# A change to a kernel

A Trainium2 kernel in raw Bass. Each change is traced through the code before it is run; then its result is given, and at the end why.

## The inputs

From the reference program:

~~~python
D_MODEL = 2048
BATCH = 1
SEQ = 256
DEPTH = 1
GRID_W = 64
N_META = 16
EPS = 1e-6
NEG_INF = -1e30
NA_HEADS = 8
NA_HEAD_DIM = 128
NA_WIN_ROWS = 8
NA_WIN_COLS = 16
NA_COL_BLOCK = 16
NA_KEY_COLS = NA_COL_BLOCK + NA_WIN_COLS
MLA_HEADS = 8
MLA_Q_RANK = 512
MLA_KV_RANK = 256
MLA_NOPE_DIM = 128
MLA_ROPE_DIM = 64
MLA_V_DIM = 128
MLA_QK_DIM = MLA_NOPE_DIM + MLA_ROPE_DIM
ROPE_THETA = 10000.0
Q_BLOCK = 128
D_FF = 5632
CONV_W = 3
NA_WIDTH = NA_HEADS * NA_HEAD_DIM
MLA_WIDTH = MLA_HEADS * MLA_V_DIM
D_MIX = NA_WIDTH + MLA_WIDTH
IN_COLS = 3 * NA_WIDTH + MLA_Q_RANK + MLA_KV_RANK + MLA_ROPE_DIM
IN_SPLITS = [NA_WIDTH, 2 * NA_WIDTH, 3 * NA_WIDTH, 3 * NA_WIDTH + MLA_Q_RANK, 3 * NA_WIDTH + MLA_Q_RANK + MLA_KV_RANK]
HEAD_DIM = 128
MOBA_HEADS = 8
MOBA_BLOCK = 256
MOBA_TOPK = 3
MOBA_Q_CHUNK = 32
SB_HEADS = 8
SB_Q_BLOCK = 128
POOL_WINDOWS = (2, 4, 8, 16)
POOL_GROUPS = len(POOL_WINDOWS)
POOL_GROUP = 256
POOL_WIDTH = POOL_GROUP * POOL_GROUPS
N_BRANCH = 3
def setup_inputs(seed=0):
    out = dict(first_inputs(seed))
    for name, value in second_inputs(seed + 1).items():
        if name != "x":
            out[name + "_2"] = value
    return out
def setup_inputs(seed=0):
    import zlib
    import numpy as np
    out = dict(_drawn_inputs(seed))
    spreads = {}
    factors = {'conv_b': 8.0,
     'norm_mix_2': 6.208,
     'norm_ffn_2': 17.829,
     'pool_scale_2': 8.0,
     'norm_final_2': 7.919,
     'rel_bias_2': 4.884}
    for name, (base, spread) in spreads.items():
        noise = np.random.default_rng([zlib.crc32(name.encode()), seed]).standard_normal(out[name].shape)
        drawn = base * np.exp(spread * noise) if base else spread * noise
        out[name] = __import__('jax').numpy.asarray(drawn.astype(out[name].dtype))
    for name, factor in factors.items():
        out[name] = (out[name] * factor).astype(out[name].dtype)
    return out
~~~

## The kernel

This version passes the check below. Parts that the changes do not touch are left out, as marked.

~~~python
from contextlib import ExitStack
import numpy as np
import concourse.bass as bass
from concourse import mybir
F32 = mybir.dt.float32
F32R = mybir.dt.float32r
ACT = mybir.ActivationFunctionType
ALU = mybir.AluOpType
AX_X = mybir.AxisListType.X
P = 128
D = 2048
DB = D // P
META = 16
SEQ = 256
L = META + SEQ
Q0 = META - 2
NQ = L - Q0
# ... lines 18 to 25 left out
FF = 5632
FFB = FF // P
# ... lines 28 to 31 left out
NA_WIDE = 216
ROPE = 64
# ... lines 34 to 39 left out
GC = 512
# ... lines 41 to 43 left out
SQ = 32
AHEAD = 2
CD = DB // 2
CF = FFB // 2
CH = HEADS // 2
CC = DB // 4
VEC_SIZES = dict(mix_g=DB, ffn_g=DB, conv_w=3 * FFB, conv_b=FFB, cq_g=CQB, ckv_g=CKVB, na_q_g=1,
                 na_k_g=1, q_nope_g=1, q_rope_g=1, k_nope_g=1, k_rope_g=1, out_g=DB, mix2_g=DB,
                 ffn2_g=DB, pool_scale=HEADS)
VEC = {name: sum(list(VEC_SIZES.values())[:i]) for i, name in enumerate(VEC_SIZES)}
NVEC = sum(VEC_SIZES.values())
# ... lines 55 to 57 left out
    def past(self, chunks, groups):
        return At(self.n + chunks, self.g + groups)
class Turn:
    def __init__(self, at, i, chunks, groups):
        assert chunks % RING == 0
        self.first, self.i, self.chunks, self.groups = at, i, chunks, groups
def chunks_behind(at, j=0):
    return at.n + j if isinstance(at, At) else at.i * at.chunks + (at.first.n + j)
def groups_behind(at, per, j=0):
    return at.g * per + j if isinstance(at, At) else at.i * (at.groups * per) + (at.first.g * per + j)
def shifted(at, chunks, groups):
    if isinstance(at, At):
        return at.past(chunks, groups)
    return Turn(at.first.past(chunks, groups), at.i, at.chunks, at.groups)
# ... lines 72 to 77 left out
def build(nc, hT, wts, vecs, ident, ones, tril, triu, cos_sin, na_bias, relT, onehot,
# ... lines 79 to 82 left out
    with ExitStack() as ctx:
        def sb(name, shape, dt=F32):
            return ctx.enter_context(nc.sbuf_tensor(name, shape, dt))
        def sem(name):
            return ctx.enter_context(nc.semaphore(name))
# ... lines 88 to 90 left out
        xs = sb("xs", [P, 2, DB, L], F32R)
        xh, xl = xs[:, 0], xs[:, 1]
# ... lines 93 to 95 left out
        vec = sb("vec", [P, NVEC])
        ident_s = sb("ident_s", [P, P])
        ones_s = sb("ones_s", [P, P])
        rstd = sb("rstd", [P, L])
        rs_a = sb("rs_a", [P, L])
        rs_b = sb("rs_b", [P, L])
        ss = sb("ss", [P, L])
        small = sb("small", [P, 4, 3])
        quads = sb("quads", [P, 2, 4, L])
        quad_a, quad_b = quads[:, 0], quads[:, 1]
        eps_s = sb("eps_s", [P, 1])
        roots = sb("roots", [P, 2])
# ... lines 108 to 110 left out
        def at(name, offset, shape, dt=F32):
            return nc.alloc_sbuf_tensor_at(name, shape, dt, offset=arena + offset)
# ... lines 113 to 160 left out
        bias = at("bias", 26112, [P, 3, NA_WIDE])
        bias2 = at("bias2", T0 + 4352, [P, 2, SEQ])
        acts = at("acts", 0, [P, 2, FFB, SEQ], F32R)
        acth, actl = acts[:, 0], acts[:, 1]
# ... lines 165 to 178 left out
        triu_s = sb("triu_s", [P, P])
        invc = sb("invc", [P, 4, META])
        ycs = at("ycs", 24576, [P, 2, HEADS, SEQ], F32R)
        ych, ycl = ycs[:, 0], ycs[:, 1]
# ... lines 183 to 189 stand in the diff
        mh, ml = ms[:, 0], ms[:, 1]
        def over_x(name, offset, shape):
            return nc.alloc_sbuf_tensor_at(name, shape, F32, offset=x_base + 4 * offset)
        y = over_x("y", 0, [P, 2, D])
        gain_row = over_x("gain_row", 2 * D, [P, D])
# ... lines 195 to 198 left out
        acc = ctx.enter_context(nc.psum_tensor("acc", [P, 4, 512], F32))
        aux = ctx.enter_context(nc.psum_tensor("aux", [P, 4, 512], F32))
        cos_s, sin_s, kpe, kpe_sq = (tab[:, k, :] for k in range(4))
        kpe_g = quad_b[0:ROPE, 3, :]
        raw_landed = [sem(f"raw_landed{s}") for s in range(RING)]
        hi_ready, lo_ready = sem("hi_ready"), sem("lo_ready")
        chunk_used = sem("chunk_used")
        block_done = sem("block_done")
        bank_free = sem("bank_free")
        group_out = sem("group_out")
        vec_landed, consts_landed, eps_ready = sem("vec_landed"), sem("consts_landed"), sem("eps_ready")
        h_half_landed = sem("h_half_landed")
        h_landed = [sem(f"h_landed{q}") for q in range(4)]
        warm_ready = sem("warm_ready")
        cq_scaled = sem("cq_scaled")
        xh_ready = sem("xh_ready")
        sq_ready, sq_used = sem("sq_ready"), sem("sq_used")
        x_ready = sem("x_ready")
        ss_ready, ss_sum, rs_ready = sem("ss_ready"), sem("ss_sum"), sem("rs_ready")
# ... lines 218 to 224 stand in the diff
        tables_landed = sem("tables_landed")
        pool_step, pool_ready = sem("pool_step"), sem("pool_ready")
        tri_ready = sem("tri_ready")
        roots_stored, roots_landed = sem("roots_stored"), sem("roots_landed")
        yb_hi, yb_ready = sem("yb_hi"), sem("yb_ready")
        m_sum, m_hi, m_ready = sem("m_sum"), sem("m_hi"), sem("m_ready")
        last_sum, last_turned = sem("last_sum"), sem("last_turned")
        row_landed, y_squared, y_times_g = sem("row_landed"), sem("y_squared"), sem("y_times_g")
        root_out, out_act, out_dve, stored = sem("root_out"), sem("out_act"), sem("out_dve"), sem("stored")
        STEPS = ("sqn", "sq", "sqa", "vc", "sums", "rs", "qk", "rt", "rh", "rl", "vtp", "vt", "scores", "sx", "exp", "p", "pt", "ptc", "ptd", "pv", "out", "done")
        S = {k: {s: sem(f"{k}_{s}") for s in STEPS} for k in ("na", "mla", "moba")}
        SB = {s: sem(f"sb_{s}") for s in ("copy", "z", "zs", "ln", "sp", "sh", "sl", "cum", "u", "exp", "a", "pv", "out", "done")}
# ... lines 237 to 257 left out
        MLA = Att("mla", QR, QT, L, KR, float(MLA_QK) ** -0.5, sx, pt, vt, osq, small, ss)
# ... lines 259 to 267 left out
        AT_OUTA = AT_OUTB.past(4 * CH, 4)
        AT_FFN = AT_OUTA.past(4 * CH, 4)
# ... lines 270 to 277 left out
        AT_FFN2 = AT_OUT2.past(4 * CD, 4)
        AT_DOWN2 = AT_FFN2.past(11 * 2 * CD, 22)
        AT_END = AT_DOWN2.past(4 * CF, 4)
        WIDE_FFN = 4
        WIDE_DOWN = WIDE_FFN + 11
        WIDE_IN2 = WIDE_DOWN + 4
# ... lines 284 to 291 stand in the diff
        NA_DMAS = 1
        MOBA_TURNS = ((0, 4, False), (4, 6, True), (6, HEADS, False))
        MOBA_LOADS = 2 * (P // COPIES) * 16
# ... lines 295 to 304 left out
        def in_turn(ap):
            return ap.rearrange("p (s a) -> p a s", s=2)
        def halves(ap):
            return ap.rearrange("p (s a) -> p s a", s=2)
        def bank(ob, n, rows=slice(0, P), first=0):
# ... lines 310 to 369 left out
        def _(pool):
# ... lines 371 to 408 left out
            for g, w in enumerate(WINDOWS):
                u = qkvu[:, 6 * HEADS + 2 * g:6 * HEADS + 2 * g + 2, :]
                src, step = u, 1
                while step < w:
# ... lines 413 to 415 left out
                    src, step = dst, 2 * step
# ... lines 417 to 427 left out
        def _(act):
# ... lines 429 to 437 left out
            def high_parts(at, count, first=0):
                for j in range(first, count):
                    high_part(at, j)
# ... lines 441 to 454 left out
            def exponentials(a, hd):
                act.wait_ge(a.s["sx"], hd + 1)
                src, scale = (aux, a.scale) if a is MLA else (a.sx, 1.0)
                for t in range(a.tiles):
                    n = a.spans[t]
                    last = act.activation(a.sx[0:a.rows, t, 0:n], src[0:a.rows, t, 0:n], ACT.Exp,
                                          bias=a.small[0:a.rows, 0, t:t + 1], scale=scale,
# ... lines 462 to 479 left out
            def outputs(a, hd, dst, gain):
                act.wait_ge(a.s["pv"], hd + 1)
                scale = vec[:, bass.ds(hd + gain, 1)]
# ... lines 483 to 496 left out
            def mla_rope_squares(hd):
                act.activation(sqr[:], flat(qrope[:, bass.ds(hd, 1), :]), ACT.Square)
                act.activation(qg[:], flat(qrope[:, bass.ds(hd, 1), :]), ACT.Copy,
                               scale=vec[0:ROPE, VEC["q_rope_g"]:VEC["q_rope_g"] + 1]).then_inc(MLA.s["sq"], 1)
# ... lines 501 to 542 left out
            def latent(at, k0, blocks, gain, c0):
                act.wait_ge(bank_free, groups_behind(at, 4, 4 + 4))
                for k in range(blocks):
                    act.activation(lath[:, k0 + k, c0:L], quad_a[:, k, c0:L], ACT.Copy,
                                   scale=vec[:, gain + k:gain + k + 1])
# ... lines 548 to 627 left out
            act.wait_ge(ss_sum, 3)
            act.activation(osq_na[:], aux[:, 3, Q0:L], ACT.Ln, scale=1.0 / (HEADS * P), bias=eps_s[:, 0:1])
            act.drain()
            act.activation(rs_a[:, 0:2], osq_na[:, 0:2], ACT.Exp, scale=-0.5)
            act.activation(by_column(rs_a[:, 2:NQ]), in_columns(osq_na[:, 2:NQ]), ACT.Exp, scale=-0.5).then_inc(rs_ready, 1)
            residual(AT_OUTA, 0, "ffn_g", slice(Q0, L), slice(Q0, L), CH, 1)
            with act.Fori(1, 4) as i:
                residual(Turn(AT_OUTA, i, CH, 1), i * 4, "ffn_g", slice(Q0, L), slice(Q0, L), CH, i + 1)
            def norm_in_first_group(at, k, done=0):
# ... lines 637 to 656 stand in the diff
                             slice(0, SEQ), CF, i * 2 + (WIDE_DOWN + k + 1))
            act.preload_act_table_set(LN_EXP)
            norm_in_first_group(AT_IN2, 5, 2)
            with act.Fori(1, 4) as i:
                high_parts(Turn(AT_IN2, i, CD, 1), CD)
            def values_by_token(at, dst):
                act.wait_ge(block_done, groups_behind(at, 3, 1))
                for t in range(2):
                    if t == 1:
                        act.wait_ge(chunk_used, chunks_behind(at, CD))
                    act.activation(dst[:, :, t * P:(t + 1) * P].rearrange("p (s e) d -> p s e d", e=2), token_values(t),
                                   ACT.Copy, scale=roots[:, t:t + 1]).then_inc(bank_free, 2)
# ... lines 669 to 673 left out
            act.wait_ge(group_out, WIDE_IN2S)
            def moba_head(at, i, by_token):
# ... lines 676 to 678 left out
                for j in range(CD):
# ... lines 680 to 684 left out
                    elif j == 5:
                        act.wait_ge(MOBA.s["pv"], i + 1)
                        act.activation(flat(yah[:, bass.ds(i, 1), :]), aux[:, 3, 0:SEQ], ACT.Copy).then_inc(MOBA.s["out"], 1)
                if by_token:
                    values_by_token(at, qkvu[:, bass.ds(i * 4 + 3 * HEADS, 4), :])
# ... lines 690 to 702 stand in the diff
            act.activation(ones_r[:], ones_s[:], ACT.Copy)
            act.activation(tril_r[:], tril_s[:], ACT.Copy).then_inc(tri_ready, 1)
            with act.Fori(0, 4) as i:
                at = Turn(AT_MERGEA, i, CD + CH, 2)
                for j in range(CD + CH):
# ... lines 708 to 714 left out
                    if step == 0:
                        act.wait_ge(SB["zs"], hd + 1)
                        act.activation(sbl[:], sbz[:], ACT.Abs)
                        act.drain()
                        act.activation(sbl[:], sbl[:], ACT.Exp, scale=-1.0)
                        act.drain()
                        act.activation(sbl[:], sbl[:], ACT.Ln, bias=1.0).then_inc(SB["ln"], 1)
                    elif j in (3, CD + 2):
                        act.wait_ge(SB["u"], hd + 1)
                        act.activation(sbl[:], sbz[:], ACT.Exp).then_inc(SB["exp"], 1)
                    elif step == 5:
                        act.wait_ge(SB["pv"], hd + 1)
                        act.activation(flat(ych[:, bass.ds(hd, 1), :]), aux[:, 3, 0:SEQ], ACT.Copy).then_inc(SB["out"], 1)
# ... lines 728 to 746 left out
            for g in range(2):
                high_part(AT_MERGEB, g)
                act.wait_ge(chunk_used, AT_POOL.n + g + 1)
# ... lines 750 to 755 left out
            with act.Fori(0, 3) as i:
# ... lines 757 to 759 left out
                act.activation(mh[:, bass.ds(i * 4, 4), :], turned[:], ACT.Copy).then_inc(m_hi, 1)
# ... lines 761 to 763 left out
            for b in range(2):
                last = act.activation(mh[:, 12 + 2 * b:14 + 2 * b, :].rearrange("p e n -> p (e n)"), aux[:, b, 0:2 * SEQ], ACT.Copy)
            last.then_inc(m_hi, 1)
            residual(AT_OUT2, 0, "ffn2_g", slice(META, L), slice(0, SEQ), CD, WIDE_OUT2 + 1, 3)
            with act.Fori(1, 4) as i:
# ... lines 769 to 775 stand in the diff
                return act.activation(y_sq[:, t, :], y[:, t, k * GC:(k + 1) * GC], ACT.Square, accum_out=sq_sums[:, t, k:k + 1])
            for k in range(4):
                at = AT_DOWN2.past(k * CF, k)
                if k:
                    high_parts(at, 3)
# ... lines 781 to 787 stand in the diff
                    act.wait_ge(y_times_g, 3)
                act.drain()
                act.activation(y_root[:, t:t + 1], sq_sums[:, t, 3:4], ACT.Ln, scale=1.0 / D, bias=sums_3[:, t:t + 1])
                act.drain()
                act.activation(y_root[:, t:t + 1], y_root[:, t:t + 1], ACT.Exp, scale=-0.5).then_inc(root_out, 1)
                act.drain()
                for k in range(2):
                    yk = y[:, t, k * GC:(k + 1) * GC]
                    act.activation(yk, yk, ACT.Copy, scale=y_root[:, t:t + 1]).then_inc(out_act, 1)
        @block.vector
        def _(dve):
            def low_part(at, j):
                j += AHEAD
                dve.wait_ge(hi_ready, chunks_behind(at, j + 1))
                if is_rope_keys(at, j):
                    dve.tensor_tensor(kpe_w[:, :, ROPE:2 * ROPE], rope_keys(slot_of(at, j)),
                                      kpe_w[:, :, 0:ROPE].bitcast(F32), ALU.subtract).then_inc(lo_ready, 1)
                    return
                dve.tensor_tensor(wlo[:, slot_of(at, j), :], raw[:, slot_of(at, j), :],
                                  whi[:, slot_of(at, j), :].bitcast(F32), ALU.subtract).then_inc(lo_ready, 1)
            def low_parts(at, count, first=0):
                for j in range(first, count):
                    low_part(at, j)
            def wait_block(at, chunks, ob):
                if ob < 3:
                    dve.wait_ge(block_done, groups_behind(at, 3, ob + 1))
                else:
                    dve.wait_ge(chunk_used, chunks_behind(at, chunks))
            def times_rms(at, chunks, dst, cols, scale=None):
                scale = rstd if scale is None else scale
                n = cols.stop - cols.start
                for ob in range(4):
                    wait_block(at, chunks, ob)
                    dve.tensor_tensor(halves(dst(ob)), bank(ob, n), halves(scale[:, cols]), ALU.mult)\
                        .then_inc(bank_free, 1)
            def sum_parts(at, chunks, dst, ahead=None):
                for ob in range(4):
                    wait_block(at, chunks, ob)
                    dve.tensor_reduce(halves(flat(dst[:, ob:ob + 1, :])), both_parts(ob), AX_X, ALU.add)\
                        .then_inc(bank_free, 1)
                if ahead:
                    low_part(*ahead)
                dve.drain()
            def sums_times_rms(at, chunks, dst, ahead=None, root=0):
                sum_parts(at, chunks, dst, ahead)
                if root:
                    dve.wait_ge(rs_ready, root)
                dve.tensor_tensor(dst, dst, rstd[:, META:L].unsqueeze(1).to_broadcast([P, 4, SEQ]), ALU.mult)\
                    .then_inc(group_out, 1)
# ... lines 837 to 841 left out
            def residual(at, b0, chunks, gain, cols, dst_cols, xh0, sq0, scale=None, done=2):
                low_parts(at, chunks, done)
                n = cols.stop - cols.start
                following = shifted(at, chunks, 1)
# ... lines 846 to 896 left out
            def outputs(a, hd, hi, lo, gain):
                dve.wait_ge(a.s["out"], hd + 1)
                scale = vec[:, bass.ds(hd + gain, 1)]
# ... lines 900 to 907 left out
                dve.tensor_tensor(a.ss[:, Q0:L], a.ss[:, Q0:L], a.osq[:], ALU.add).then_inc(a.s["done"], 1)
# ... lines 909 to 960 left out
                dve.sem_inc(a.s["done"], 1)
# ... lines 962 to 1043 left out
            for j in range(6 * CD):
                hd, step = j // 6, j % 6
                na = hd - 4
                def evict_group():
                    if j % CD == CD - 1:
                        half, part = divmod(j // CD, 3)
                        c0 = 0 if part else Q0
# ... lines 1051 to 1108 left out
            for hd in range(4, HEADS):
                at = AT_OUTB.past((hd - 4) * CH, hd - 4)
                if hd == 4:
                    outputs(MLA, HEADS - 1, mixbh, mixbl, VEC["out_g"] + HEADS)
                    dve.drain()
                    dve.sem_inc(ss_ready, 1)
# ... lines 1115 to 1126 left out
                if hd == 4:
                    dve.wait_ge(rs_ready, 2)
                    dve.memset(ss[:], 0.0)
                dve.drain()
                for ob in range(4):
                    wait_block(at, CH, ob)
                    dve.tensor_tensor(halves(oq[:, ob, :]), bank(ob, NQ), halves(rs_b[:, 0:NQ]), ALU.mult).then_inc(bank_free, 1)
            outputs(NA, HEADS - 1, mixah, mixal, VEC["out_g"])
            add_to_h(HEADS - 1)
            dve.drain()
            dve.sem_inc(ss_ready, 1)
            low_parts(AT_OUTA, 2)
            dve.wait_ge(rs_ready, 3)
            residual(AT_OUTA, 0, CH, "ffn_g", slice(Q0, L), slice(Q0, L), lambda b: DB + b, 5, rs_a)
            with dve.Fori(1, 4) as i:
# ... lines 1142 to 1194 stand in the diff
                             slice(META, L), slice(0, SEQ), lambda b: i * 8 + (2 * DB + 4 * k + b), i * 2 + (9 + k))
            low_parts(AT_IN2, CD, 2)
            sums_times_rms(AT_IN2, CD, qkvu[:, 0:4, :], None, 5)
            dve.memset(ss[:], 0.0)
            with dve.Fori(1, 4) as i:
# ... lines 1200 to 1204 left out
            def moba_head(at, i, by_token):
                for j in range(CD):
# ... lines 1207 to 1211 left out
                    elif j == 5:
                        dve.wait_ge(MOBA.s["out"], i + 1)
                        dve.tensor_tensor(flat(yal[:, bass.ds(i, 1), :]), aux[:, 3, 0:SEQ],
                                          flat(yah[:, bass.ds(i, 1), :]).bitcast(F32), ALU.subtract)\
                            .then_inc(MOBA.s["done"], 1)
# ... lines 1217 to 1268 left out
            def turn_over(first, last):
                for n in range(first, last):
                    a, c = n // 4 * SQ, n % 4
                    rows = slice(c * SQ, (c + 1) * SQ)
                    done = dve.transpose(turned[rows].rearrange("p e (t n) -> p t e n", t=2)[:, :, :, a:a + SQ],
                                         gated[a:a + SQ].rearrange("p t (e c k) -> p t e c k", e=4, k=SQ)[:, :, :, c, :])
                return done
# ... lines 1276 to 1299 left out
            with dve.Fori(0, 3) as i:
                at = Turn(AT_MERGEB.past(CD + CH, 2), i, CD + CH, 2)
                dve.drain()
# ... lines 1303 to 1309 left out
                dve.tensor_tensor(ml[:, bass.ds(i * 4, 4), :], turned[:], mh[:, bass.ds(i * 4, 4), :].bitcast(F32),
                                  ALU.subtract).then_inc(m_ready, 1)
# ... lines 1312 to 1316 left out
            for b in range(2):
                last = dve.tensor_tensor(ml[:, 12 + 2 * b:14 + 2 * b, :].rearrange("p e n -> p (e n)"), aux[:, b, 0:2 * SEQ],
                                         mh[:, 12 + 2 * b:14 + 2 * b, :].rearrange("p e n -> p (e n)").bitcast(F32), ALU.subtract)
            last.then_inc(m_ready, 1)
            residual(AT_OUT2, 0, CD, "ffn2_g", slice(META, L), slice(0, SEQ), lambda b: 3 * DB + b, 13, done=3)
# ... lines 1322 to 1328 stand in the diff
                              h[c:c + SQ, 4 * k:4 * k + 4, META:L].rearrange("p e (t a i) -> p t e a i", t=2, i=SQ)[:, :, :, a, :])
            def add_product(k, t):
                at = AT_DOWN2.past(k * CF, k)
                if t == 0:
                    dve.wait_ge(block_done, groups_behind(at, 3, 1))
                else:
                    dve.wait_ge(chunk_used, chunks_behind(at, CF))
                yk = halves(y[:, t, k * GC:(k + 1) * GC])
                dve.tensor_tensor(yk, in_order(acc[:, 2 * t + k % 2, 0:GC]), yk, ALU.add).then_inc(bank_free, 2)
            def times_g(k):
                dve.wait_ge(y_squared, k + 1)
                yk = y[:, :, k * GC:(k + 1) * GC]
# ... lines 1341 to 1348 stand in the diff
                    if k and j == 19:
                        if k == 1:
                            dve.wait_ge(row_landed, 16)
# ... lines 1352 to 1359 stand in the diff
            for t in range(2):
                add_product(3, t)
                dve.wait_ge(root_out, t + 1)
# ... lines 1363 to 1367 left out
        def _(pe):
            def wide_chunk(at, j, chunks, x, x_hi, halfway=None):
                slot = slot_of(at, j)
                pe.wait_ge(lo_ready, chunks_behind(at, j + 1))
                for ob in range(4):
                    if halfway and ob == 2:
                        halfway()
                    if j == 0:
                        pe.wait_ge(bank_free, groups_behind(at, 4, ob + 1))
# ... lines 1377 to 1386 left out
                        else:
                            low()
                            last = high(False, True)
# ... lines 1390 to 1396 stand in the diff
                    if halfway and t == 1:
# ... lines 1398 to 1405 stand in the diff
                        kt = 2 * j + k
                        hi, lo = (weights_in_turn(w[:, slot, k * GC:(k + 1) * GC]) for w in (whi, wlo))
                        pe.matmul(dst, x[:, 0, kt, cols], hi, start=kt == 0, stop=False)
                        pe.matmul(dst, x[:, 1, kt, cols], hi, start=False, stop=False)
                        last = pe.matmul(dst, x[:, 0, kt, cols], lo, start=False, stop=kt == 2 * chunks - 1)
                    if j == chunks - 1 and t == 0:
                        last.then_inc(block_done, 3)
                last.then_inc(chunk_used, 1)
            def chunk(at, j, chunks, x_hi, x_lo, n, blocks=4, width=P, row=GC, per_chunk=2, halfway=None):
                slot = slot_of(at, j)
                pe.wait_ge(lo_ready, chunks_behind(at, j + 1))
                for ob in range(blocks):
                    if halfway and ob == 2:
                        halfway()
                    if j == 0:
                        pe.wait_ge(bank_free, groups_behind(at, 4, ob + 1))
# ... lines 1422 to 1429 left out
                    if j == chunks - 1 and ob < blocks - 1:
                        last.then_inc(block_done, 1 if ob < blocks - 2 else 5 - blocks)
                last.then_inc(chunk_used, 1)
            def group(at, chunks, *args, waits={}, **kwargs):
                for j in range(chunks):
                    if j in waits:
                        pe.wait_ge(*waits[j])
                    (wide_chunk if len(args) == 2 else chunk)(at, j, chunks, *args, **kwargs)
# ... lines 1438 to 1440 left out
            def norm_in_first_group(at, xs, x0):
                for j in range(CD):
                    if j % 2 == 0:
                        pe.wait_ge(x_ready, x0 + j // 2 + 1)
                    (wide_chunk if len(xs) == 2 else chunk)(at, j, CD, *xs)
                    if j == CD - 3:
                        token_sums(x_ready, x0 + 4)
# ... lines 1448 to 1454 left out
            def weigh_values(a, hd):
# ... lines 1456 to 1458 left out
                if a is NA:
                    def product(kt, q0, q1, start, stop):
# ... lines 1461 to 1477 left out
            def both(t, first=0):
                cols = slice(first, first + SEQ)
                return (lambda kt: t[:, :, kt, cols].rearrange("p k (s a) -> p k a s", s=2),
                        lambda kt: in_turn(t[:, 0, kt, cols]))
# ... lines 1482 to 1564 left out
            for j in range(6 * CD):
# ... lines 1566 to 1591 left out
                elif step == 5:
                    if na >= 0:
                        pe.wait_ge(NA.s["done"], na + 2)
# ... lines 1595 to 1597 left out
            for hd in range(4, HEADS):
# ... lines 1599 to 1603 left out
                for j in range(CH):
                    chunk(at, j, CH, xq(mixbh), xq(mixbl), NQ, halfway=finish_head if j == 3 else None)
                    if j == 0:
                        na_scores(hd)
                        pe.wait_ge(MLA.s["done"], HEADS + 1)
                    elif j == 1 and hd == 4:
                        token_sums(ss_ready, 1)
                    elif j == 2:
                        pe.wait_ge(rs_ready, 2)
                        na_values(hd)
                        transpose_probabilities(NA, hd)
            for j in range(CH):
                pe.wait_ge(NA.s["done"], 2 * j + 3)
                if j == 2:
                    token_sums(ss_ready, 2, ss_na)
# ... lines 1619 to 1638 stand in the diff
                group(Turn(AT_IN2, i, CD, 1), CD, *both(xs))
            for g in range(4, 6):
                for j in range(CD):
                    token_chunk(AT_IN2.past(g * CD, g), j, CD, xs)
            def moba_head(at, i, by_token):
                for j in range(CD):
# ... lines 1645 to 1648 left out
                    if j == 0:
                        pe.wait_ge(MOBA.s["qk"], i + 1)
                        pe.wait_ge(MOBA.s["done"], i + 1)
# ... lines 1652 to 1662 left out
            pe.wait_ge(MOBA.s["done"], HEADS + 1)
            pe.wait_ge(bank_free, 4 * AT_MERGEA.g + 2)
# ... lines 1665 to 1703 left out
            for g in range(2):
# ... lines 1705 to 1715 left out
                last.then_inc(chunk_used, 1)
            merge(AT_MERGEB, ybs, (yb_ready, 2))
            for j in range(CD):
                if j == 2:
                    pe.wait_ge(last_sum, 3)
                    for e in range(4):
                        for t in range(2):
                            last = pe.transpose(aux[:, e // 2, e % 2 * SEQ + t * P:e % 2 * SEQ + (t + 1) * P],
                                                gated[:, t, e * P:(e + 1) * P], ident_s[:])
                    last.then_inc(last_turned, 1)
                if j % 2 == 0:
                    pe.wait_ge(m_ready, j // 2 + 1)
# ... lines 1728 to 1734 stand in the diff
                cols = slice(t * P, (t + 1) * P)
                for n in range(2):
                    kt = 2 * j + n
                    hi, lo = (weights_in_turn(w[:, slot, n * GC:(n + 1) * GC]) for w in (whi, wlo))
                    pe.matmul(dst, acth[:, kt, cols], hi, start=kt == 0, stop=False)
                    pe.matmul(dst, actl[:, kt, cols], hi, start=False, stop=False)
                    last = pe.matmul(dst, acth[:, kt, cols], lo, start=False, stop=kt == 2 * CF - 1)
                if j == CF - 1 and t == 0:
                    last.then_inc(block_done, 3)
                elif t == 1:
                    last.then_inc(chunk_used, 1)
            for k in range(4):
                at = AT_DOWN2.past(k * CF, k)
                together = CF if k < 3 else CF - RING
                for j in range(together):
                    if k == 0 and j in (0, CF - 2):
                        pe.wait_ge(act_ready, 21 + (j > 0))
# ... lines 1752 to 1758 stand in the diff
                        pe.wait_ge(lo_ready, at.n + j + 1)
                        down_tile(at, k, j, t)
def _blocks(a, n):
    return np.ascontiguousarray(np.asarray(a).reshape(n, P).T)
def _chunks(w, c0, c1, rows=2, width=GC):
# ... lines 1764 to 1768 left out
def _rows_by_column(w):
    m = np.arange(GC)
    return w.reshape(-1, GC, w.shape[1])[:, m % 2 * (GC // 2) + m // 2].reshape(w.shape)
def _layout(inputs):
    f = {k: np.asarray(v) for k, v in inputs.items()}
    one = {k: f[k][0] for k in ("w_in", "w_q_up", "w_kv_up", "w_out", "w_gate", "w_up", "w_down", "w_in_2", "w_pool_2",
                                "w_br_a_2", "w_br_b_2", "w_br_c_2", "w_out_2", "w_gate_2", "w_up_2", "w_down_2")}
    stream = []
    def groups(w, lo=0, hi=None):
        for c in range(lo, w.shape[1] if hi is None else hi, GC):
            stream.append(_chunks(w, c, c + GC))
# ... lines 1780 to 1809 left out
    for b, name in ((2, "w_br_c_2"), (1, "w_br_b_2")):
        if b == 1:
            stream.append(wp.transpose(0, 3, 1, 2, 4).reshape(2, P, CE))
        for c in range(0, D, GC):
            groups(w2, gates + b * D + c, gates + b * D + c + GC)
            groups(one[name], c, c + GC)
    groups(_rows_by_column(one["w_out_2"]))
# ... lines 1817 to 1823 stand in the diff
        c = np.zeros((P, 1), np.float32)
        c[:n, 0] = a
        return c
    cols = dict(
        mix_g=_blocks(f["mix_norm_g"], DB), ffn_g=_blocks(f["ffn_norm_g"], DB),
        conv_w=_blocks(f["conv_w"], 3 * FFB), conv_b=_blocks(f["conv_b"], FFB),
# ... lines 1830 to 1877 left out
def kernel(**inputs):
# ... lines 1879 to 1883 left out
    for name in _ARGS:
        a = np.ascontiguousarray(given[name])
        arrays[f"in_{name}"] = a
        args.append(nc.dram_tensor(f"in_{name}", a.shape, F32, kind="ExternalInput").ap())
# ... lines 1888 to 1892 left out
~~~

## The check

Each version is built for the chip and then run in the instruction-level simulator with its race detector on. The run must end, and the outputs must be finite and agree with the reference within bounds. A version can fail by a data race, a semaphore race, a deadlock, NaN or inf, wrong values, a read of memory that it has not written, or a refusal by the build. The simulator fills memory that was never written with NaN and refuses most reads of bytes that still belong to an earlier tile. The race detector takes semaphore waits and drains, with what follows from them, as order. Queue order serves between TensorE's matmuls and transposes, except in the row-tile case below; on another engine it does not order a compute instruction's write after an earlier compute instruction's read, whatever the distance. It also counts as data races, when nothing orders them, two engines on one PSUM bank and 32-partition quadrant, reads included; two matmuls from different row tiles of one tiling mode into one bank and quadrant; and two Pool instructions in which different Q7 cores both read or both write the same 16 partitions, the cores being counted from each operand's start partition. A wait on an engine's compute instruction covers its earlier compute instructions. Most reads of SBUF or PSUM bytes last written under another tensor's name are refused, padding included.

## Change 1, to the kernel above

~~~diff
--- before.py
+++ after.py
@@ -183,7 +183,7 @@
         ybs = at("ybs", 40960, [P, 2, HEADS, SEQ], F32R)
         ybh, ybl = ybs[:, 0], ybs[:, 1]
         msum = at("msum", T0, [P, 4, 2, GC])
-        turned = at("turned", 0, [P, 4, SEQ])
+        turned = at("turned", 90496, [P, 4, SEQ])
         gate_s = spare[:, 0:2 * GC].rearrange("p (t c) -> p t c", t=2)
         gated = spare[:, 4 * L:4 * L + 2 * GC].rearrange("p (t c) -> p t c", t=2)
         ms = at("ms", T0 - 4 * DB * SEQ, [P, 2, DB, SEQ], F32R)
@@ -218,7 +218,7 @@
         lat_hi, lat_ready, lat_sum, lat_rs = sem("lat_hi"), sem("lat_ready"), sem("lat_sum"), sem("lat_rs")
         lat_added = sem("lat_added")
         silu_in, silu_out = sem("silu_in"), sem("silu_out")
-        act_hi, act_ready = sem("act_hi"), sem("act_ready")
+        act_hi, act_ready, act_turned = sem("act_hi"), sem("act_ready"), sem("act_turned")
         bias_landed, bias_free = sem("bias_landed"), sem("bias_free")
         dist_landed, dist_sum, dist_ready, dist_stored = (
             sem("dist_landed"), sem("dist_sum"), sem("dist_ready"), sem("dist_stored"))
@@ -284,8 +284,6 @@
         WIDE_IN2S = WIDE_IN2 + 4
         WIDE_MERGEA = WIDE_IN2S + 6
         WIDE_OUT2 = WIDE_MERGEA
-        WIDE_FFN2 = WIDE_OUT2 + 4
-        WIDE_DOWN2 = WIDE_FFN2 + 22
         assert nc.sbuf_base <= arena
         assert AT_END.n + RING == NCH
         NCONST = 3 * 16
@@ -637,20 +635,18 @@
                 high_parts(at, CD - 1, done)
                 inv_rms(rstd[:], aux[:, 3, 0:L], D, ss_sum, k, rs_ready)
                 high_part(at, CD - 1)
-            def ffn(start, turn0, k, before_silu, done, wide):
-                def turn(at, i, first):
-                    norm_in_first_group(at, k, first) if first else high_parts(at, CD, 2)
-                    high_parts(shifted(at, CD, 1), before_silu)
-                    act.wait_ge(silu_in, i + (turn0 + 1))
-                    act.activation(quad_b[:, :, 0:SEQ], quad_b[:, :, 0:SEQ], ACT.Silu).then_inc(silu_out, 1)
-                    high_parts(shifted(at, CD, 1), CD, before_silu)
-                    high_parts(shifted(at, 2 * CD, 2), 2)
-                    act.wait_ge(group_out, wide(i))
-                    act.activation(acth[:, bass.ds(i * 4, 4), :], quad_a[:, :, 0:SEQ], ACT.Copy).then_inc(act_hi, 1)
-                turn(start, 0, done)
-                with act.Fori(1, 11) as i:
-                    turn(Turn(start, i, 2 * CD, 2), i, 0)
-            ffn(AT_FFN, 0, 4, 3, 2, lambda i: i + (WIDE_FFN + 1))
+            def ffn_turn(at, i, first):
+                norm_in_first_group(at, 4, 2) if first else high_parts(at, CD, 2)
+                high_parts(shifted(at, CD, 1), 3)
+                act.wait_ge(silu_in, i + 1)
+                act.activation(quad_b[:, :, 0:SEQ], quad_b[:, :, 0:SEQ], ACT.Silu).then_inc(silu_out, 1)
+                high_parts(shifted(at, CD, 1), CD, 3)
+                high_parts(shifted(at, 2 * CD, 2), 2)
+                act.wait_ge(group_out, i + (WIDE_FFN + 1))
+                act.activation(acth[:, bass.ds(i * 4, 4), :], quad_a[:, :, 0:SEQ], ACT.Copy).then_inc(act_hi, 1)
+            ffn_turn(AT_FFN, 0, True)
+            with act.Fori(1, 11) as i:
+                ffn_turn(Turn(AT_FFN, i, 2 * CD, 2), i, False)
             with act.Fori(0, 2) as i:
                 for k in range(2):
                     residual(shifted(Turn(AT_DOWN, i, 2 * CF, 2), k * CF, k), i * 8 + 4 * k, "mix2_g", slice(META, L),
@@ -690,13 +686,13 @@
             for first, last, by_token in MOBA_TURNS:
                 with act.Fori(first, last) as i:
                     moba_head(Turn(AT_IN2S, i, CD, 1), i, by_token)
-            def gates_by_token(at):
+            def gates_by_token(at, func=ACT.Sigmoid):
                 act.wait_ge(bank_free, groups_behind(at, 4, 4))
                 act.wait_ge(block_done, groups_behind(at, 3, 1))
                 for t in range(2):
                     if t == 1:
                         act.wait_ge(chunk_used, chunks_behind(at, CD))
-                    act.activation(gate_s[:, t, :], acc[:, t, 0:GC], ACT.Sigmoid, scale=roots[:, t:t + 1])\
+                    act.activation(gate_s[:, t, :], acc[:, t, 0:GC], func, scale=roots[:, t:t + 1])\
                         .then_inc(bank_free, 2)
             act.wait_ge(MOBA.s["done"], HEADS + 1)
             act.wait_ge(tables_landed, 48)
@@ -769,7 +765,27 @@
                 residual(Turn(AT_OUT2, i, CD, 1), i * 4, "ffn2_g", slice(META, L), slice(0, SEQ), CD,
                          i + (WIDE_OUT2 + 1))
             act.preload_act_table_set(LN_EXP)
-            ffn(AT_FFN2, 11, 6, 1, 2, lambda i: i * 2 + (WIDE_FFN2 + 2))
+            def ffn2_rest(at):
+                gates_by_token(at, ACT.Silu)
+                high_parts(shifted(at, CD, 1), CD, 2)
+                high_parts(shifted(at, 2 * CD, 2), 2)
+            def turned_high(i):
+                act.wait_ge(act_turned, i + 1)
+                act.activation(acth[:, bass.ds(i * 4, 4), :], turned[:], ACT.Copy).then_inc(act_hi, 1)
+            high_parts(AT_FFN2, CD, 2)
+            act.wait_ge(ss_sum, 6)
+            act.activation(roots[:], aux[:, 2:4, 0:1].rearrange("p b o -> p (b o)"), ACT.Ln, scale=1.0 / D, bias=eps_s[:, 0:1])
+            act.drain()
+            act.activation(roots[:], roots[:], ACT.Exp, scale=-0.5)
+            act.drain()
+            high_parts(AT_FFN2.past(CD, 1), 2)
+            ffn2_rest(AT_FFN2)
+            with act.Fori(0, 10) as i:
+                at = Turn(AT_FFN2.past(2 * CD, 2), i, 2 * CD, 2)
+                high_parts(at, CD, 2)
+                turned_high(i)
+                high_parts(shifted(at, CD, 1), 2)
+                ffn2_rest(at)
             act.preload_act_table_set(LN_EXP)
             def square_sums(t, k):
                 act.wait_ge(bank_free, 4 + 4 * (AT_DOWN2.g + k) + 2 * (t + 1))
@@ -781,7 +797,10 @@
                     for t in range(2):
                         last = square_sums(t, k - 1)
                     last.then_inc(y_squared, 1)
-                high_parts(at, CF if k < 3 else CF - AHEAD, 3 if k else 2)
+                if k == 0:
+                    high_parts(at, CD, 2)
+                    turned_high(10)
+                high_parts(at, CF if k < 3 else CF - AHEAD, 3 if k else CD)
             for t in range(2):
                 square_sums(t, 3)
                 if t == 0:
@@ -1142,53 +1161,43 @@
                 residual(Turn(AT_OUTA, i, CH, 1), i * 4, CH, "ffn_g", slice(Q0, L), slice(Q0, L),
                          lambda b: i * 4 + (DB + b), i + 5, rs_a)
             dve.memset(quad_a[:, :, NQ:NQ + 1], 0.0)
-            def ffn(start, turn0, k, conv, done):
-                c0 = Q0 if conv else META
-                nt = L - c0
-                def turn(at, i, done=2):
-                    low_parts(at, CD, done)
-                    if conv:
-                        dve.wait_ge(rs_ready, k)
-                        times_rms(at, CD, lambda ob: quad_a[:, ob, 0:nt], slice(c0, L))
-                    else:
-                        sums_times_rms(at, CD, quad_b[:, :, 0:SEQ], (shifted(at, CD, 1), 0), k)
-                    dve.drain()
-                    if conv:
-                        for tap in range(3):
-                            low_part(shifted(at, CD, 1), tap)
-                            if tap:
-                                dve.drain()
-                            for ob in range(4):
-                                w = vec[:, bass.ds(i * 4 + (VEC["conv_w"] + tap * FFB + ob), 1)]
-                                src = quad_a[:, ob, 1 + tap:1 + tap + SEQ]
-                                if tap == 0:
-                                    last = dve.tensor_scalar(quad_b[:, ob, 0:SEQ], src, w,
-                                                             vec[:, bass.ds(i * 4 + (VEC["conv_b"] + ob), 1)],
-                                                             ALU.mult, ALU.add)
-                                else:
-                                    last = dve.scalar_tensor_tensor(quad_b[:, ob, 0:SEQ], src, w, quad_b[:, ob, 0:SEQ],
-                                                                    ALU.mult, ALU.add)
-                        last.then_inc(silu_in, 1)
-                    else:
-                        dve.sem_inc(silu_in, 1)
-                    at = shifted(at, CD, 1)
-                    low_parts(at, CD - 2, 3 if conv else 1)
-                    dve.wait_ge(silu_out, i + (turn0 + 1))
-                    dve.tensor_tensor(quad_b[:, :, 0:SEQ], quad_b[:, :, 0:SEQ],
-                                      rstd[:, META:L].unsqueeze(1).to_broadcast([P, 4, SEQ]), ALU.mult)
-                    low_parts(at, CD, CD - 2)
-                    product, following = quad_a[:, :, 0:SEQ], shifted(at, CD, 1)
-                    sum_parts(at, CD, product, (following, 0))
-                    dve.tensor_tensor(product, product, quad_b[:, :, 0:SEQ], ALU.mult).then_inc(group_out, 1)
-                    low_part(following, 1)
-                    dve.wait_ge(act_hi, i + (turn0 + 1))
-                    dve.tensor_tensor(actl[:, bass.ds(i * 4, 4), :], quad_a[:, :, 0:SEQ],
-                                      acth[:, bass.ds(i * 4, 4), :].bitcast(F32), ALU.subtract).then_inc(act_ready, 1)
-                turn(start, 0, done)
-                with dve.Fori(1, 11) as i:
-                    turn(Turn(start, i, 2 * CD, 2), i)
-                dve.memset(ss[:], 0.0)
-            ffn(AT_FFN, 0, 4, True, 2)
+            def ffn_turn(at, i):
+                low_parts(at, CD, 2)
+                dve.wait_ge(rs_ready, 4)
+                times_rms(at, CD, lambda ob: quad_a[:, ob, 0:NQ], slice(Q0, L))
+                dve.drain()
+                for tap in range(3):
+                    low_part(shifted(at, CD, 1), tap)
+                    if tap:
+                        dve.drain()
+                    for ob in range(4):
+                        w = vec[:, bass.ds(i * 4 + (VEC["conv_w"] + tap * FFB + ob), 1)]
+                        src = quad_a[:, ob, 1 + tap:1 + tap + SEQ]
+                        if tap == 0:
+                            last = dve.tensor_scalar(quad_b[:, ob, 0:SEQ], src, w,
+                                                     vec[:, bass.ds(i * 4 + (VEC["conv_b"] + ob), 1)],
+                                                     ALU.mult, ALU.add)
+                        else:
+                            last = dve.scalar_tensor_tensor(quad_b[:, ob, 0:SEQ], src, w, quad_b[:, ob, 0:SEQ],
+                                                            ALU.mult, ALU.add)
+                last.then_inc(silu_in, 1)
+                at = shifted(at, CD, 1)
+                low_parts(at, CD - 2, 3)
+                dve.wait_ge(silu_out, i + 1)
+                dve.tensor_tensor(quad_b[:, :, 0:SEQ], quad_b[:, :, 0:SEQ],
+                                  rstd[:, META:L].unsqueeze(1).to_broadcast([P, 4, SEQ]), ALU.mult)
+                low_parts(at, CD, CD - 2)
+                product, following = quad_a[:, :, 0:SEQ], shifted(at, CD, 1)
+                sum_parts(at, CD, product, (following, 0))
+                dve.tensor_tensor(product, product, quad_b[:, :, 0:SEQ], ALU.mult).then_inc(group_out, 1)
+                low_part(following, 1)
+                dve.wait_ge(act_hi, i + 1)
+                dve.tensor_tensor(actl[:, bass.ds(i * 4, 4), :], quad_a[:, :, 0:SEQ],
+                                  acth[:, bass.ds(i * 4, 4), :].bitcast(F32), ALU.subtract).then_inc(act_ready, 1)
+            ffn_turn(AT_FFN, 0)
+            with dve.Fori(1, 11) as i:
+                ffn_turn(Turn(AT_FFN, i, 2 * CD, 2), i)
+            dve.memset(ss[:], 0.0)
             with dve.Fori(0, 2) as i:
                 for k in range(2):
                     residual(shifted(Turn(AT_DOWN, i, 2 * CF, 2), k * CF, k), i * 8 + 4 * k, CF, "mix2_g",
@@ -1322,7 +1331,37 @@
             with dve.Fori(1, 4) as i:
                 residual(Turn(AT_OUT2, i, CD, 1), i * 4, CD, "ffn2_g", slice(META, L), slice(0, SEQ),
                          lambda b: i * 4 + (3 * DB + b), i + 13)
-            ffn(AT_FFN2, 11, 6, False, 2)
+            def products_by_token(at):
+                up, following = shifted(at, CD, 1), shifted(at, 2 * CD, 2)
+                low_parts(up, CD)
+                low_part(following, 0)
+                for t in range(2):
+                    if t == 0:
+                        dve.wait_ge(block_done, groups_behind(up, 3, 1))
+                    else:
+                        dve.wait_ge(chunk_used, chunks_behind(up, CD))
+                    dve.wait_ge(bank_free, groups_behind(at, 4, 4 + 2 * (t + 1)))
+                    dve.scalar_tensor_tensor(gated[:, t, :], acc[:, 2 + t, 0:GC], roots[:, t:t + 1], gate_s[:, t, :],
+                                             ALU.mult, ALU.mult).then_inc(bank_free, 2)
+                low_part(following, 1)
+                dve.drain()
+            def turned_parts(at, i):
+                for k in range(4):
+                    turn_over(4 * k, 4 * k + 3)
+                    low_part(at, 2 + k)
+                    last = turn_over(4 * k + 3, 4 * k + 4)
+                last.then_inc(act_turned, 1)
+                low_parts(at, CD, 6)
+                dve.wait_ge(act_hi, i + 12)
+                dve.tensor_tensor(actl[:, bass.ds(i * 4, 4), :], turned[:], acth[:, bass.ds(i * 4, 4), :].bitcast(F32),
+                                  ALU.subtract).then_inc(act_ready, 1)
+            low_parts(AT_FFN2, CD, 2)
+            products_by_token(AT_FFN2)
+            with dve.Fori(0, 10) as i:
+                at = Turn(AT_FFN2.past(2 * CD, 2), i, 2 * CD, 2)
+                turned_parts(at, i)
+                products_by_token(at)
+            turned_parts(AT_DOWN2, 10)
             def turn_h(k, n):
                 a, c = n // 4, n % 4 * SQ
                 dve.transpose(y[a * SQ:(a + 1) * SQ, :, k * GC:(k + 1) * GC].rearrange("p t (e f) -> p t e f", e=4)[:, :, :, c:c + SQ],
@@ -1341,8 +1380,9 @@
                 return dve.tensor_tensor(yk, yk, gain_row[:, k * GC:(k + 1) * GC].unsqueeze(1).to_broadcast([P, 2, GC]), ALU.mult)
             for k in range(4):
                 at = AT_DOWN2.past(k * CF, k)
-                for j in range(0 if k else 2, CF if k < 3 else CF - AHEAD):
-                    low_part(at, j)
+                for j in range(0 if k else 6, CF if k < 3 else CF - AHEAD):
+                    if k or j >= CD:
+                        low_part(at, j)
                     if k and j == 0:
                         for t in range(2):
                             add_product(k - 1, t)
@@ -1352,8 +1392,9 @@
                         last = times_g(k - 1)
                         if k < 3:
                             last.then_inc(y_times_g, 1)
-                    if 3 <= j < 19:
-                        turn_h(k, j - 3)
+                    first = 3 if k else 6
+                    if first <= j < first + 16:
+                        turn_h(k, j - first)
             dve.tensor_reduce(sums_3[:], sq_sums[:, :, 0:3], AX_X, ALU.add)
             dve.drain()
             dve.tensor_scalar(sums_3[:], sums_3[:], 1.0 / D, EPS, ALU.mult, ALU.add).then_inc(y_times_g, 1)
@@ -1390,7 +1431,7 @@
                     if j == chunks - 1 and ob < 3:
                         last.then_inc(block_done, 1)
                 last.then_inc(chunk_used, 1)
-            def token_chunk(at, j, chunks, x, pair=None, halfway=None):
+            def token_chunk(at, j, chunks, x, pair=None, halfway=None, early=False):
                 slot = slot_of(at, j)
                 pe.wait_ge(lo_ready, chunks_behind(at, j + 1))
                 for t in range(2):
@@ -1398,8 +1439,8 @@
                         halfway()
                     if j == 0 and pair is None:
                         pe.wait_ge(bank_free, groups_behind(at, 4, token_bank(t) + 1))
-                    elif j == 0 and t == 0:
-                        pe.wait_ge(bank_free, groups_behind(at, 4))
+                    elif j == 0 and (early or t == 0):
+                        pe.wait_ge(bank_free, groups_behind(at, 4, t + 1 if early else 0))
                     dst = acc[:, token_bank(t) if pair is None else 2 * pair + t, 0:GC]
                     cols = slice(t * P, (t + 1) * P)
                     for k in range(2):
@@ -1619,20 +1660,17 @@
                 chunk(AT_OUTA, j, CH, xq(mixah), xq(mixal), NQ)
             with pe.Fori(1, 4) as i:
                 group(Turn(AT_OUTA, i, CH, 1), CH, xq(mixah), xq(mixal), NQ)
-            def ffn(start, c0, c1, n, x0):
-                def turn(at, first):
-                    gate = both(xs, c0) if n == SEQ else (
-                        lambda kt: in_turn(xh[:, kt, c0:c0 + n]), lambda kt: in_turn(xl[:, kt, c0:c0 + n]), n)
-                    norm_in_first_group(at, gate, x0) if first else group(at, CD, *gate)
-                    group(shifted(at, CD, 1), CD, *both(xs, c1))
-                turn(start, True)
-                with pe.Fori(1, 11) as i:
-                    turn(Turn(start, i, 2 * CD, 2), False)
+            def ffn_turn(at, first):
+                gate = (lambda kt: in_turn(xh[:, kt, Q0:L]), lambda kt: in_turn(xl[:, kt, Q0:L]), NQ)
+                norm_in_first_group(at, gate, 8) if first else group(at, CD, *gate)
+                group(shifted(at, CD, 1), CD, *both(xs, META))
             def down(start, a0):
                 for k in range(4):
                     group(start.past(k * CF, k), CF, *both(acts),
                           waits={0: (act_ready, a0 + 10), CF - 2: (act_ready, a0 + 11)} if k == 0 else {})
-            ffn(AT_FFN, Q0, META, NQ, 8)
+            ffn_turn(AT_FFN, True)
+            with pe.Fori(1, 11) as i:
+                ffn_turn(Turn(AT_FFN, i, 2 * CD, 2), False)
             down(AT_DOWN, 0)
             norm_in_first_group(AT_IN2, both(xs), 12)
             with pe.Fori(1, 4) as i:
@@ -1728,7 +1766,23 @@
                 wide_chunk(AT_OUT2, j, CD, *both(ms))
             for i in range(1, 4):
                 group(AT_OUT2.past(i * CD, i), CD, *both(ms))
-            ffn(AT_FFN2, 0, 0, SEQ, 16)
+            for j in range(CD):
+                if j % 2 == 0:
+                    pe.wait_ge(x_ready, 16 + j // 2 + 1)
+                token_chunk(AT_FFN2, j, CD, xs, 0, early=True)
+                if j == CD - 2:
+                    for t in range(2):
+                        last = pe.matmul(aux[:, 2 + t, 0:1], ss[:, META + t * P:META + (t + 1) * P], ones_s[:, 0:1],
+                                         start=True, stop=True)
+                    last.then_inc(ss_sum, 1)
+            for j in range(CD):
+                token_chunk(AT_FFN2.past(CD, 1), j, CD, xs, 1)
+            with pe.Fori(1, 11) as i:
+                at = Turn(AT_FFN2, i, 2 * CD, 2)
+                for j in range(CD):
+                    token_chunk(at, j, CD, xs, 0)
+                for j in range(CD):
+                    token_chunk(shifted(at, CD, 1), j, CD, xs, 1)
             def down_tile(at, k, j, t):
                 slot = slot_of(at, j)
                 dst = acc[:, 2 * t + k % 2, 0:GC]
@@ -1752,7 +1806,7 @@
                     pe.wait_ge(lo_ready, at.n + j + 1)
                     for t in range(2):
                         if j == 0:
-                            pe.wait_ge(bank_free, 4 * at.g + (2 * t + 1 if k == 0 else 0))
+                            pe.wait_ge(bank_free, 4 * at.g + (2 * t if k == 0 else 0))
                         down_tile(at, k, j, t)
                 for t in range(2):
                     for j in range(together, CF):
@@ -1817,7 +1871,7 @@
     for c in range(0, FF, GC):
         groups(one["w_gate_2"], c, c + GC)
         groups(one["w_up_2"], c, c + GC)
-    groups(one["w_down_2"])
+    groups(_rows_by_column(one["w_down_2"]))
     stream.append(np.zeros((RING, P, CE), np.float32))
     wts = np.concatenate(stream)
     def column(a, n=P):
~~~

### Trace

1. The hunks, in the diff's order.
   - `turned` moves from arena offset 0 to 90496 (4096 bytes).
   - `act_turned` is added.
   - `WIDE_FFN2` and `WIDE_DOWN2` go.
   - ACT: `ffn` becomes `ffn_turn` for the first FFN. `gates_by_token` takes a function. The second FFN is rewritten by token with `roots`, `gate_s`, `turned_high`, `act_hi`. The down loop splits its high parts at CD.
   - DVE: `ffn_turn`, then `products_by_token` (acc banks 2 and 3, `gated`), `turned_parts` and `turn_over`, `act_turned`. In the down loop, `turn_h` for k = 0 moves from j = 3..18 to j = 6..21.
   - PE: `token_chunk` gets `early`. The second FFN runs in bank pairs 0 and 1, with token sums in aux banks 2 and 3. The down product's first wait changes to 2*t.
   - Host: `w_down_2` rows are permuted.

2. Place of `turned`. `acts` holds 2*44*256*4 = 90112 bytes from 0, so 90496 lies past it. `ms` ends at T0+16384, and T0 is left out, so that border cannot be checked. `turn_over` n = 0..15 covers four partition quarters and four 32-token columns for both t, so every byte is written before it is read.

3. Statistics. PE waits `x_ready` 16+3+1 = 20 at j = 6, the count that `token_sums(x_ready, x0 + 4)` used with x0 = 16. The two matmuls give per-token sums, and `ss_sum` reaches 6, which ACT awaits. `roots` goes Ln, drain, Exp, drain, then serves as a scale. Earlier ACT reads of `roots` raised `bank_free`, which PE awaited well before `ss_sum` 6. The overwrite is therefore ordered.

4. Banks. Let G be the first gate group. `bank_free` is 4 ahead of the groups freed.
   - `early`: t = 0 waits 4G+1 (bank 0 of the previous group) and t = 1 waits 4G+2 (bank 1).
   - The up group waits 4(G+1), so all of group G-1 is free.
   - In later turns, group g on a pair waits 4g, which frees group g-2 on that pair.
   - Down k = 0, banks 0 and 2: 4g frees the last gate, and 4g+2 frees up bank 2. Down k = 1, banks 1 and 3: 4(g+1) frees the whole last up group.

   These counts agree.

5. Can DVE's own +2 in `products_by_token` satisfy its t = 1 wait of 4G+8 before ACT's second gate? ACT t = 0 plus DVE t = 0 would sum to that. However, `low_parts(up, CD)` comes first. It waits on `hi_ready` of parts that ACT issues after both gate activations (`high_parts(shifted(at, CD, 1), CD, 2)`). A wait on an engine's compute instruction covers its earlier compute instructions, so both gates are finished.

6. Does the next turn overwrite `gate_s` early? ACT waits `groups_behind(at, 4, 4)`, which includes both DVE products of the turn before. That orders the write.

7. `gated` and `turned` on DVE. Products write `gated`, then `dve.drain()`, then `turn_over` reads it. The next products follow the `act_hi` wait, which follows `act_turned` on the last transpose, so they come after the reads. `turned` is read by the subtract after that same wait. The next `turn_over` follows the drain in `products_by_token`.

8. Counts. The first FFN leaves `act_hi` and `act_ready` at 11. Trip i waits 12+i: 12 first, 17 in a middle trip, 22 at i = 10. PE down waits 21 at j = 0 (kt 0..39) and 22 at j = 20 (kt 40 on). The last turn's low parts 2..7 of AT_DOWN2 are followed by 8..21 in the loop, so none repeats.

9. Deadlock. In a trip ACT does gate parts 2..7, waits `act_turned`, then does up parts 0 and 1 and the gates. DVE's transposes need only gate low parts up to 5 among themselves, and those high parts were issued before ACT's wait. PE needs low parts through 5 for gate chunk 7. No cycle appears.

10. Layout. `_rows_by_column` is the permutation already used for `w_out_2`, most of whose input passes through the same `turn_over`. Values look consistent.

11. The moved `turn_h`. For k = 0, `first = 3 if k else 6` with `first <= j < first + 16` gives n = 13 at j = 19, n = 14 at j = 20 and n = 15 at j = 21, each after `low_part(at, j)`. The transposes write `y[96:128, :, 0:512]` for these n. At k = 1, j = 0, after one `low_part`, `add_product(0, t)` reads `y[:, t, 0:512]`. What orders that read after those writes? There is no drain in the printed loop. `add_product` waits `block_done` for t = 0 and `chunk_used` for t = 1, both for group 0.

12. PE's final chunk 21 waits `lo_ready` at.n+22. `low_part` adds AHEAD = 2, so chunk 21 comes from `low_part(at, 19)`. That increment precedes n = 13, 14 and 15 in the queue. Previously the last transpose stood at j = 18, just before `low_part(at, 19)`, and so was covered. For k = 1..3 it still is.

13. Could the intervening `low_part(AT_DOWN2.past(CF, 1), 0)` close it? Its `hi_ready` wait concerns chunk 24, on ACT. ACT's path there shows no wait on DVE after `low_part(at, 21)`. Even a `raw` or `wlo` slot release could at most follow `lo_ready` of chunk 23, whose increment comes before n = 15. The only later DVE increment is that low part's own, for chunk 24, and `add_product` waits on nothing that needs chunk 24. So n = 15 stays unordered whatever RING is.

14. Does queue order help? The Trainium skill's VectorE page says the pipeline drain between operations is not a data-visibility fence, and that a same-engine read after write needs a semaphore. It also says one intervening DVE operation removed the stale read in measurement. The detector, though, takes waits and drains as order, and between compute instructions it grants queue order only to TensorE's matmuls and transposes, except in the row-tile case. The code itself drains between taps even with a `low_part` in between.

15. Weighing. Semaphore counts, banks, loop order and layout close on the printed lines. The remaining fault sits on every schedule: DVE writes `y` in `turn_h(0, 15)` and reads it in `add_product(0, 0)` with neither drain nor covering wait. The likely result is a data race report on `y`. The doubt is whether the detector accepts the intervening operation as distance enough for a read after a write.

Verdict before the run: it fails with a data race (chance of passing: 27 in 100).

### Result

The version failed with a data race.

~~~text
RaceCondition: Single-core race (core 0)
READ(y_109) without proper synchronization with prior op WRITE(y_109) which is DVE instruction #2217, but this READ is only synchronized with DVE instructions through #2216.
Prior Instruction I-6601 : DVE StreamTranspose out=[dt.float32@y_109_set+393248:[[4096, 32], [2048, 2], [128, 4], [1, 32]]] in=[dt.float32@h_set+139376:[[4352, 32], [128, 2], [272, 4], [1, 32]]] 
Current Instruction I-6611 : DVE TensorTensor out=[dt.float32@y_109_set:[[4096, 128], [1, 512]]] in=[dt.float32@acc_set:[[2048, 128], [1, 2], [2, 256]], dt.float32@y_109_set:[[4096, 128], [1, 512]]] op=AluOpType.add  update:S[bank_free]+=2
~~~

## Trying a fix

Steps 11 to 13 found it. The output offset 393248 is 96*4096 + 32, so #2217 is `turn_h(0, 13)`; coverage through #2216 stops at `low_part(at, 19)`. A `dve.drain()` before the first `add_product` orders transposes 13, 14 and 15 and keeps their new places.

~~~diff
--- before.py
+++ after.py
@@ -1385,4 +1385,5 @@
                         low_part(at, j)
                     if k and j == 0:
+                        dve.drain()
                         for t in range(2):
                             add_product(k - 1, t)
~~~

The drain stands after every `turn_h(0, n)` and before both reads of `y`, so it closes all three pairs. It changes no semaphore count and no space. For k = 2 and 3 it is only extra order. The remaining risk is a later fault that the first one hid, in values or in the output tail; the counts and the row permutation agree, so that risk weighs little. Chance of passing: 90 in 100.

The patched version passed the check.

The run confirms the cause and the cure; the patched version was not run on a chip. The drain completes all the late transposes of k = 0 before `add_product(0, 0)`. Each of the three transposes writes both halves of `y`, so with the two reads the pairs are six, not three; the drain stands between the writes and the reads of all six. At k = 2 and 3 it adds order that is not needed. A drain under `k == 1` alone would order the same writes and reads, but was not tried.

## Why change 1 failed

The deciding rule is the check's: on DVE queue order does not serve, only waits and drains, with what follows from them. Before the change n = 15 stood at j = 18, ahead of `low_part(at, 19)`, so the wait on `block_done` covered every transpose.

On a chip, harm is unlikely. The Trainium skill's VectorE page measures a stale read between consecutive operations, gone with one intervening operation. Each of these transposes has at least one `low_part` before the read. That is a measurement, not a guarantee; no chip run was made.

The trace in hindsight. The verdict before the run was right, and steps 11 to 13 decided it. Step 15 singles out `turn_h(0, 15)`; the message reports n = 13, one of the three listed in step 12, and the same cause holds for all three. Step 15 left open whether the detector accepts intervening operations as order; the message settles that it does not, as step 14 read the rule. Steps 2 and 13 touched left-out lines, T0 and RING. The message bears out step 13: no later order reached the write it names. The patched version leaves the place of `turned` as the change set it, and its run reported nothing against that place.

To carry over. When writes are moved later in an engine's program, recount which increment the later reader's wait really covers. A write queued after that increment needs a drain or another wait under this check, even on the same engine; between compute instructions, queue order serves only for TensorE's matmuls and transposes, and not for two matmuls from different row tiles of one tiling mode into one bank and quadrant.
